# Residual trunk layer with mLSTM, causal pooling and squared-ReLU feed-forward

A Trainium2 kernel in Tile, and a series of changes to it. Each change is traced through the code, then its result is given.

The kernel projects 1,024 tokens in two halves of 512 and builds each product of `mm3` from three F32R matmuls over hi and lo parts, most of them made by `split`. A software clock (`later`, `tick`) interleaves the gate stages, the chunked mLSTM and the transposes with the projections. The output projection with the first layer norm leaves the tokens in `zp`, and the feed-forward then runs as jobs of seven block products per round and phase, followed by the second layer norm. Each tag owns a fixed number of slots; `bigp` and `gsp` are closed before `fq` opens, while `const`, `wp`, `rawp`, `zp` and `small` stay open to the end. Engines and DMAs are ordered by the tracked reads and writes of tiles and by slot releases, and `after` adds scheduling edges.

## The inputs

The reference program's inputs, by name, type and shape:

~~~text
x: float32 [1, 1024, 1024]
w_in: float32 [1, 1024, 2568]
b_gate: float32 [1, 8]
w_conv: float32 [1, 4, 1024]
hn_g: float32 [1, 512]
w_pool: float32 [1, 4, 128, 128]
pool_scale: float32 [1, 512]
w_out: float32 [1, 1024, 1024]
ln1_g: float32 [1, 1024]
ln1_b: float32 [1, 1024]
w_ff1: float32 [1, 1024, 4096]
w_ff2: float32 [1, 4096, 1024]
ln2_g: float32 [1, 1024]
ln2_b: float32 [1, 1024]
~~~

## The kernel

This version passes the check below.

~~~python
import math
from contextlib import ExitStack
import concourse.bass as bass
import concourse.tile as tile
from concourse import mybir
from concourse._compat import with_exitstack
from concourse.masks import make_identity
F32 = mybir.dt.float32
F32R = mybir.dt.float32r
I32 = mybir.dt.int32
AF = mybir.ActivationFunctionType
ALU = mybir.AluOpType
P = 128
ALPHA = 2.0 ** 0.25
EPS = 1e-5
NEG = -1.0e30
@with_exitstack
def trunk_layer(ctx: ExitStack, tc: tile.TileContext, x, w_in, b_gate, w_conv, hn_g,
                w_pool, pool_scale, w_out, ln1_g, ln1_b, w_ff1, w_ff2, ln2_g, ln2_b, out):
    nc = tc.nc
    pe, act, dve, pool, sp = nc.tensor, nc.scalar, nc.vector, nc.gpsimd, nc.sync
    x, out = x[0], out[0]
    w_in, b_gate, w_conv, hn_g = w_in[0], b_gate[0:1], w_conv[0], hn_g[0:1]
    w_pool, pool_scale, w_out = w_pool[0], pool_scale[0], w_out[0]
    w_ff1, w_ff2 = w_ff1[0], w_ff2[0]
    S, D = x.shape
    DFF = w_ff1.shape[1]
    KB = D // P
    NH = 4
    HT = 512
    TT = HT // P
    OQ, OK, OV, OO, OP = 0, 512, 1024, 1544, 2056
    const = ctx.enter_context(tc.tile_pool(name="const", bufs=1))
    wp = ctx.enter_context(tc.tile_pool(name="wp", bufs=14))
    rawp = ctx.enter_context(tc.tile_pool(name="rawp", bufs=6))
    zp = ctx.enter_context(tc.tile_pool(name="zp", bufs=8))
    small = ctx.enter_context(tc.tile_pool(name="small", bufs=2))
    ps_mm = ctx.enter_context(tc.tile_pool(name="ps_mm", bufs=4, space=bass.MemoryType.PSUM))
    ps_ml = ctx.enter_context(tc.tile_pool(name="ps_ml", bufs=2, space=bass.MemoryType.PSUM))
    ps_tr = ctx.enter_context(tc.tile_pool(name="ps_tr", bufs=2, space=bass.MemoryType.PSUM))
    dram = ctx.enter_context(tc.tile_pool(name="dram", bufs=2, space=bass.MemoryType.DRAM))
    early = ExitStack()
    bigp = early.enter_context(tc.tile_pool(name="bigp", bufs=39))
    gsp = early.enter_context(tc.tile_pool(name="gsp", bufs=1))
    cnt = [0]
    anchor = [None]
    def nm(s):
        cnt[0] += 1
        return f"{s}_{cnt[0]}"
    def big(shape, dt=F32, name="b"):
        return bigp.tile(shape, dt, tag="big", name=nm(name))
    def sml(shape, tag, bufs=2):
        return small.tile(shape, F32, tag=tag, name=nm(tag), bufs=bufs)
    def mmps(shape):
        return ps_mm.tile(shape, F32, tag="mm", name=nm("mm"))
    def mlps(shape):
        return ps_ml.tile(shape, F32, tag="ml", name=nm("ml"))
    def trps(shape):
        return ps_tr.tile(shape, F32, tag="tr", name=nm("tr"))
    def split(hi, lo, src):
        act.copy(hi, src)
        dve.tensor_tensor(lo, src, hi.bitcast(F32), ALU.subtract)
    def after(ins, anchor):
        tc.add_manual_dep(
            ins.ins, anchor.ins.name,
            mybir.DependencyInfo(mybir.DependencyClass.NoSync, mybir.DependencyReason.DATA),
            reason="start of the load")
    def wpiece(src, n, before=None):
        raw = rawp.tile([P, 2, n], F32, tag="raw", name=nm("raw"))
        sp.dma_start(raw, src)
        if before is not None:
            before()
        hi = wp.tile([P, 2, n], F32R, tag="w", name=nm("whi"))
        lo = wp.tile([P, 2, n], F32R, tag="w", name=nm("wlo"))
        split(hi, lo, raw)
        return hi, lo
    def wcols(w, c0, n, lo=0, hi=KB // 2, split_after=None):
        ps = []
        for i in range(lo, hi):
            src = w[2 * i * P:2 * (i + 1) * P, c0:c0 + n].rearrange("(two p) c -> p two c", p=P)
            ps.append(wpiece(src, n, split_after))
        return ps
    def mm3(ps, lh, ll, rh, rl, start, stop, grow=False):
        pe.matmul(ps, lhsT=lh, rhs=rh, start=start, stop=False, skip_group_check=grow)
        pe.matmul(ps, lhsT=lh, rhs=rl, start=False, stop=False, skip_group_check=grow)
        return pe.matmul(ps, lhsT=ll, rhs=rh, start=False, stop=stop, skip_group_check=grow)
    clock = [0]
    tasks = []
    def later(lag, fn):
        tasks.append((clock[0] + lag, len(tasks), fn))
    def tick(n=1):
        for _ in range(n):
            clock[0] += 1
            while True:
                due = [t for t in tasks if t is not None and t[0] <= clock[0]]
                if not due:
                    break
                t = min(due)
                tasks[t[1]] = None
                t[2]()
    ident = const.tile([P, P], F32, name="ident")
    make_identity(nc, ident)
    ones = const.tile([1, P], F32, name="ones")
    pool.memset(ones, 1.0)
    zcol = const.tile([16, 1], F32, name="zcol")
    pool.memset(zcol, 0.0)
    tri = const.tile([P, P], F32, name="tri")
    pool.memset(tri, 1.0)
    pool.affine_select(out=tri, in_=tri, pattern=[[1, P]], compare_op=ALU.is_ge, fill=0.0,
                       base=0, channel_multiplier=-1)
    mask = const.tile([P, P], F32, name="mask")
    pool.memset(mask, 0.0)
    pool.affine_select(out=mask, in_=mask, pattern=[[1, P]], compare_op=ALU.is_ge, fill=NEG,
                       base=0, channel_multiplier=-1)
    rcnt = const.tile([P, 16], F32, name="rcnt")
    for t in range(16):
        pool.memset(rcnt[:, t:t + 1], 1.0 / (t + 1))
    xraw = {}
    def load_x(jp, hc, parts=1):
        raw = rawp.tile([P, 2, 512], F32, tag="raw", name=nm("xraw"))
        n = 2 // parts
        for i in range(0, 2, n):
            sp.dma_start(raw[:, i:i + n, :], x[(2 * jp + i) * P:(2 * jp + i + n) * P, hc * 512:(hc + 1) * 512]
                         .rearrange("(two p) c -> p two c", p=P))
        xraw[jp, hc] = raw
    xT = {}
    def xT_alloc(hf):
        for kb in range(KB):
            if hf == 0:
                t = zp.tile([P, 2, HT], F32R, tag="z", name=nm("xT"))
            elif kb < 3:
                t = wp.tile([P, 2, HT], F32R, tag="w", name=nm("xT"))
            elif kb < 4:
                t = rawp.tile([P, 2, HT], F32R, tag="raw", name=nm("xT"))
            else:
                xT[hf, kb] = (big([P, HT], F32R, "xTh"), big([P, HT], F32R, "xTl"))
                continue
            xT[hf, kb] = (t[:, 0, :], t[:, 1, :])
    def x_transpose(hf, j, hc):
        raw = xraw[hf * 2 + j, hc]
        for kp in range(2 * hc, 2 * hc + 2):
            ps = trps([P, 2, 2, P])
            for b in range(2):
                for a in range(2):
                    kc = (2 * kp + a) % 4
                    pe.transpose(ps[:, a, b, :], raw[:, b, kc * P:(kc + 1) * P], ident)
            for a in range(2):
                hi, lo = xT[hf, 2 * kp + a]
                split(hi[:, 2 * j * P:(2 * j + 2) * P], lo[:, 2 * j * P:(2 * j + 2) * P],
                      ps[:, a].rearrange("p b t -> p (b t)"))
    xT_alloc(0)
    load_x(0, 0, 2)
    load_x(0, 1)
    with tc.manual_schedule(engines={mybir.EngineType.Activation, mybir.EngineType.DVE}):
        w_first = wcols(w_in, OO, 512, 0, 1, split_after=lambda: x_transpose(0, 0, 0))
        w_first += wcols(w_in, OO, 512, 1, 2, split_after=lambda: x_transpose(0, 0, 1))
    w_first += wcols(w_in, OO, 512, 2, 4)
    epsc = const.tile([P, 1], F32, name="epsc")
    pool.memset(epsc, EPS)
    bg = const.tile([P, 8], F32, name="bg")
    hng = big([P, 512], name="hng")
    prow = big([36, P], name="prow")
    pcol = const.tile([P, 36], F32, name="pcol")
    wpl = big([P, 4, P], name="wpl")
    wph, wpll = big([P, 4, P], F32R, "wph"), big([P, 4, P], F32R, "wpll")
    def load_small():
        for t, src in ((hng, hn_g.to_broadcast([P, 512])),
                       (prow[0:32, :], w_conv.rearrange("j (b p) -> (j b) p", p=P)),
                       (prow[32:36, :], pool_scale.rearrange("(b p) -> b p", p=P)),
                       (wpl, w_pool.rearrange("g c d -> c g d")),
                       (bg, b_gate.to_broadcast([P, 8]))):
            after(pool.dma_start(t, src), anchor[0])
    def small_parameters():
        ps = trps([P, 36])
        pe.transpose(ps, prow, ident[:36, :36])
        dve.tensor_copy(pcol, ps)
        split(wph, wpll, wpl)
    qkc = const.tile([P, 8, 3], F32, name="qkc")
    pc = const.tile([P, 4, 15], F32, name="pc")
    pool.memset(qkc, 0.0)
    pool.memset(pc, 0.0)
    mst = const.tile([1, 4], F32, name="mst")
    pool.memset(mst, 0.0)
    og, v1, qT, kT, gt, yTp, yTm = {}, {}, {}, {}, {}, {}, {}
    def o_evac(c, ps):
        if c < TT:
            og[c] = big([P, 512], name="og")
        else:
            if c % 2 == 0:
                og["pair"] = zp.tile([P, 2, 512], F32, tag="z", name=nm("og"))
            og[c] = og["pair"][:, c % 2, :]
        src = ps
        if c >= TT:
            act.copy(og[c], ps)
            src = og[c]
        def gate():
            act.activation(og[c], src, AF.Sigmoid)
            pool.tensor_tensor(og[c], og[c], hng, ALU.mult)
        if c < TT:
            gate()
        else:
            later(6, gate)
    def proj_o(hf):
        w = w_first if hf == 0 else wcols(w_in, OO, 512)
        for jp in range(TT // 2):
            js = (2 * jp, 2 * jp + 1)
            if hf == 0 and jp == 1:
                for hc in range(2):
                    load_x(1, hc)
                    x_transpose(0, 1, hc)
            pss = [mmps([P, 512]) for _ in js]
            for kb in range(KB):
                wh, wl = w[kb // 2]
                for j, ps in zip(js, pss):
                    s = slice(j * P, (j + 1) * P)
                    anchor[0] = mm3(ps, xT[hf, kb][0][:, s], xT[hf, kb][1][:, s],
                                    wh[:, kb % 2, :], wl[:, kb % 2, :], kb == 0, kb == KB - 1)
                if hf == 0 and jp == 0 and kb == 0:
                    load_small()
                if kb == 3:
                    tick()
            for j, ps in zip(js, pss):
                o_evac(hf * TT + j, ps)
            tick()
    def proj_vg(hf):
        w = wcols(w_in, OV, 520)
        gt[hf] = sml([P, TT, 8], "gt")
        for j in range(TT):
            c = hf * TT + j
            s = slice(j * P, (j + 1) * P)
            v1[c] = big([P, 4, 129], name="v1")
            pool.memset(v1[c][:, :, 128:129], 1.0)
            parts = ((0, 256), (256, 264))
            pss = [mmps([P, 264]) for _ in parts]
            for kb in range(KB):
                wh, wl = w[kb // 2]
                for ps, (c0, n) in zip(pss, parts):
                    mm3(ps[:, :n], xT[hf, kb][0][:, s], xT[hf, kb][1][:, s],
                        wh[:, kb % 2, c0:c0 + n], wl[:, kb % 2, c0:c0 + n], kb == 0, kb == KB - 1)
            for part, ps in enumerate(pss):
                act.copy(v1[c][:, 2 * part:2 * part + 2, 0:128],
                         ps[:, 0:256].rearrange("p (h d) -> p h d", d=P))
            dve.tensor_tensor(gt[hf][:, j, :], pss[1][:, 256:264], bg, ALU.add)
            tick()
    def chan_mm(hf, w, cbs):
        pss = [mmps([P, HT]) for _ in cbs]
        for kb in range(KB):
            wh, wl = w[kb // 2]
            for cb, ps in zip(cbs, pss):
                s = slice(cb * P, (cb + 1) * P)
                anchor[0] = mm3(ps, wh[:, kb % 2, s], wl[:, kb % 2, s], xT[hf, kb][0], xT[hf, kb][1],
                                kb == 0, kb == KB - 1)
            if kb == 3:
                tick()
        return pss
    def proj_qk(hf, which, w=None):
        w = w or wcols(w_in, (OQ, OK)[which], 512)
        dst = (qT, kT)[which]
        for j in range(TT):
            c = hf * TT + j
            if hf == 0:
                dst[c] = big([P, 4, P], name="qk")
            else:
                if which == 1:
                    qT["pair", c] = zp.tile([P, 2, 4, P], F32, tag="z", name=nm("qk"))
                dst[c] = qT["pair", c][:, which]
        for cp in (0, 2):
            for cb, ps in zip((cp, cp + 1), chan_mm(hf, w, (cp, cp + 1))):
                b = 4 * which + cb
                u = big([P, HT + 3], name="u")
                dve.tensor_copy(u[:, 0:3], qkc[:, b, :])
                act.copy(u[:, 3:], ps)
                if hf == 0:
                    dve.tensor_copy(qkc[:, b, :], u[:, HT:HT + 3])
                a = big([P, HT], name="cv")
                dve.tensor_scalar(a, u[:, 0:HT], pcol[:, b:b + 1], None, op0=ALU.mult)
                for j in range(1, 4):
                    dve.scalar_tensor_tensor(a, u[:, j:j + HT], pcol[:, 8 * j + b:8 * j + b + 1], a,
                                             op0=ALU.mult, op1=ALU.add)
                for j in range(TT):
                    act.activation(dst[hf * TT + j][:, cb, :], a[:, j * P:(j + 1) * P], AF.Silu)
            tick()
        return w
    def pool_mean(hf, g, ps):
        win = 2 << g
        u = big([P, HT + 15], name="pu")
        pool.tensor_copy(u[:, 0:15], pc[:, g, :])
        act.copy(u[:, 15:], ps)
        if hf == 0:
            pool.tensor_copy(pc[:, g, :], u[:, HT:HT + 15])
        sa = big([P, HT + 15], name="ps")
        dve.tensor_tensor(sa[:, 1:], u[:, 1:], u[:, :HT + 14], ALU.add)
        step = 2
        while step < win:
            sb = big([P, HT + 15], name="ps")
            lo = 2 * step - 1
            dve.tensor_tensor(sb[:, lo:], sa[:, lo:], sa[:, lo - step:HT + 15 - step], ALU.add)
            sa = sb
            step *= 2
        if hf == 0:
            tmp = sml([P, 16], "ptmp", 1)
            pool.tensor_tensor(tmp[:, :win], sa[:, 15:15 + win], rcnt[:, :win], ALU.mult)
            pool.tensor_tensor(tmp[:, :win], tmp[:, :win], u[:, 15:15 + win], ALU.subtract)
        d = sa[:, 15:]
        dve.scalar_tensor_tensor(d, d, 1.0 / win, u[:, 15:], op0=ALU.mult, op1=ALU.subtract)
        if hf == 0:
            pool.tensor_copy(d[:, :win], tmp[:, :win])
        dh, dl = big([P, HT], F32R, "dh"), big([P, HT], F32R, "dl")
        dve.tensor_copy(dh, d)
        dve.tensor_tensor(dl, d, dh.bitcast(F32), ALU.subtract)
        return dh, dl
    def pool_map(hf, g, dh, dl):
        yp = mlps([P, HT])
        mm3(yp, wph[:, g, :], wpll[:, g, :], dh, dl, True, True)
        sc = pcol[:, 32 + g:33 + g]
        yh, yl = big([P, HT], F32R, "yph"), big([P, HT], F32R, "ypl")
        act.activation(yh, yp, AF.Copy, scale=sc)
        dve.scalar_tensor_tensor(yl, yp, sc, yh.bitcast(F32), op0=ALU.mult, op1=ALU.subtract)
        yTp[hf, g] = (yh, yl)
    def proj_p(hf):
        w = wcols(w_in, OP, 512)
        for gp in (0, 2):
            for g, ps in zip((gp, gp + 1), chan_mm(hf, w, (gp, gp + 1))):
                d = pool_mean(hf, g, ps)
                later(4, lambda g=g, d=d: pool_map(hf, g, *d))
            tick()
    G = {}
    def gates_stages(hf):
        g8 = gt[hf]
        iv, fv = g8[:, :, 0:4], g8[:, :, 4:8]
        v3 = lambda t: t.rearrange("p (c h) -> p c h", h=4)
        af, u, lnu, t1 = (sml([P, 16], n, 1) for n in ("g_af", "g_u", "g_ln", "g_t1"))
        lf = sml([P, 16], "g_lf", 1)
        ab = sml([P, 2, 16], "g_ab")
        dve.scalar_tensor_tensor(v3(af), fv, -1.0, fv, op0=ALU.mult, op1=ALU.min)
        act.activation(af, af, AF.Exp)
        dve.tensor_scalar(u, af, 1.0, None, op0=ALU.add)
        act.activation(lnu, u, AF.Ln)
        dve.scalar_tensor_tensor(t1, u, -1.0, af, op0=ALU.add, op1=ALU.subtract)
        dve.reciprocal(u, u)
        dve.tensor_tensor(t1, t1, u, ALU.mult)
        dve.tensor_tensor(t1, lnu, t1, ALU.subtract)
        dve.scalar_tensor_tensor(v3(lf), fv, 0.0, v3(t1), op0=ALU.min, op1=ALU.subtract)
        yield
        pa = trps([P, 16])
        pe.matmul(pa, lhsT=tri, rhs=lf, start=True, stop=True)
        dve.tensor_copy(ab[:, 0, :], pa)
        dve.tensor_tensor(v3(ab[:, 1, :]), iv, v3(ab[:, 0, :]), ALU.subtract)
        yield
        pt = trps([16, 2, P])
        for i in range(2):
            pe.transpose(pt[:, i, :], ab[:, i, :], ident)
        abT = big([16, 2, P], name="g_abT")
        dve.tensor_copy(abT, pt)
        cm = big([16, P], name="g_cm")
        dve.tensor_tensor_scan(cm, zcol.to_broadcast([16, P]), abT[:, 1, :], -3.0e38, op0=ALU.add, op1=ALU.max)
        yield
        pr = trps([1, 2, 16])
        pe.transpose(pr[:, 0, :], abT[:, 0, P - 1:P], ident[:16, :16])
        pe.transpose(pr[:, 1, :], cm[:, P - 1:P], ident[:16, :16])
        row = sml([1, 2, 16], "g_row", 1)
        dve.tensor_copy(row, pr)
        dve.tensor_tensor(row[:, 1, :], row[:, 1, :], row[:, 0, :], ALU.add)
        m = sml([1, 20], "g_m", 1)
        gm = sml([1, 16], "g_gm", 1)
        dve.tensor_copy(m[:, 0:4], mst)
        for c in range(TT):
            s, s2 = slice(4 * c, 4 * c + 4), slice(4 * c + 4, 4 * c + 8)
            dve.tensor_tensor(gm[:, s], row[:, 0, s], m[:, s], ALU.add)
            dve.tensor_tensor(m[:, s2], gm[:, s], row[:, 1, s], ALU.max)
        dve.tensor_copy(mst, m[:, 16:20])
        rr = sml([1, 2, 16], "g_rr", 1)
        dve.tensor_tensor(rr[:, 0, :], row[:, 0, :], m[:, 4:20], ALU.subtract)
        dve.tensor_tensor(rr[:, 1, :], gm, m[:, 4:20], ALU.subtract)
        yield
        pb = trps([P, 2, 16])
        pe.matmul(pb.rearrange("p a b -> p (a b)"), lhsT=ones, rhs=rr.rearrange("p a b -> p (a b)"),
                  start=True, stop=True)
        so, ep = sml([P, 16], "g_so"), sml([P, 16], "g_ep")
        act.activation(so, pb[:, 1, :], AF.Exp)
        dve.tensor_tensor(ep, ab[:, 1, :], pb[:, 0, :], ALU.add)
        act.activation(ep, ep, AF.Exp)
        pm = trps([16, 1])
        pe.transpose(pm, m[:, 0:16], ident[:1, :1])
        mp = sml([16, 1], "g_mp", 1)
        dve.tensor_copy(mp, pm)
        gs = big([16, 2, P], name="g_gs")
        dve.tensor_scalar(gs[:, 0, :], cm, mp, -1.0, op0=ALU.max, op1=ALU.mult)
        act.activation(gs[:, 1, :], gs[:, 0, :], AF.Exp, bias=mp)
        th = big([16, P], name="g_th")
        dve.scalar_tensor_tensor(th, gs[:, 0, :], 0.5 * math.log(P), abT[:, 0, :],
                                 op0=ALU.add, op1=ALU.subtract)
        act.activation(th, th, AF.Exp)
        yield
        pth = trps([P, 16])
        pe.transpose(pth, th, ident[:16, :16])
        thr = sml([P, 16], "g_thr")
        dve.tensor_copy(thr, pth)
        dr = dram.tile([2, 16, P], F32, tag="bounce", name=nm("bounce"))
        act.dma_start(dr.rearrange("a r t -> r a t"), gs)
        G[hf] = dict(so=so, ep=ep, b=ab, thr=thr, dr=dr)
    def gates(hf):
        st = gates_stages(hf)
        for lag in (0, 2, 3, 5, 6, 8):
            later(lag, lambda: next(st, None))
    def rsqrt_eps(v, n):
        w, y, t = (sml([P, n], f"r{n}_{i}") for i in "wyt")
        dve.tensor_scalar(w, v, EPS, None, op0=ALU.add)
        dve.tensor_scalar(y.bitcast(I32), w.bitcast(I32), 1, None, op0=ALU.logical_shift_right)
        dve.tensor_scalar(y.bitcast(I32), y.bitcast(I32), -1, 0x5F3759DF, op0=ALU.mult, op1=ALU.add)
        dve.tensor_scalar(w, w, -0.5, None, op0=ALU.mult)
        for _ in range(3):
            if n == 1:
                dve.scalar_tensor_tensor(t, y, y, w, op0=ALU.mult, op1=ALU.mult)
            else:
                dve.tensor_tensor(t, y, y, ALU.mult)
                dve.tensor_tensor(t, t, w, ALU.mult)
            dve.scalar_tensor_tensor(y, t, 1.5, y, op0=ALU.add, op1=ALU.mult)
        return y
    C = big([P, 4, 129], name="C")
    def mlstm_stages(c):
        hf, j = divmod(c, TT)
        g = G[hf]
        last = c == S // P - 1
        ng = big([P, 4, P], name="ng")
        si = big([P, 4, P], name="si") if c else None
        for i, t in ((0, ng), (1, si))[:2 if c else 1]:
            src = g["dr"][i, 4 * j:4 * j + 4, :]
            sp.dma_start(t.rearrange("p h t -> p (h t)"),
                         src.rearrange("h t -> (h t)").unsqueeze(0).to_broadcast([P, 512]))
        pool.tensor_tensor(ng, ng, mask.unsqueeze(1).to_broadcast([P, 4, P]), ALU.add)
        for h in range(4):
            act.activation(ng[:, h, :], ng[:, h, :], AF.Exp, bias=g["b"][:, 1, 4 * j + h:4 * j + h + 1])
        yield
        q, k, v = qT[c], kT[c], v1[c]
        ps = mlps([P, 4, P])
        for h in range(4):
            pe.matmul(ps[:, h, :], lhsT=k[:, h, :], rhs=q[:, h, :], start=True, stop=True)
        dve.tensor_tensor(ng, ng, ps, ALU.mult)
        if c:
            pool.tensor_tensor(si, si, q, ALU.mult)
        if not last:
            pk = trps([P, 4, P])
            for h in range(4):
                pe.transpose(pk[:, h, :], k[:, h, :], ident)
            kt = big([P, 4, P], name="kt")
            act.copy(kt, pk)
            vs = big([P, 4, 129], name="vs")
            pool.tensor_tensor(vs, v, g["ep"][:, 4 * j:4 * j + 4].unsqueeze(2).to_broadcast([P, 4, 129]),
                               ALU.mult)
        yield
        o = big([P, 4, 129], name="o")
        for hp in range(2):
            po = mlps([P, 2, 129])
            for i in range(2):
                h = 2 * hp + i
                if c:
                    pe.matmul(po[:, i, :], lhsT=si[:, h, :], rhs=C[:, h, :], start=True, stop=False)
                pe.matmul(po[:, i, :], lhsT=ng[:, h, :], rhs=v[:, h, :], start=(c == 0), stop=True)
            act.copy(o[:, 2 * hp:2 * hp + 2, :], po)
        if not last:
            for hp in range(2):
                pcl = mlps([P, 2, 129])
                for i in range(2):
                    h = 2 * hp + i
                    pe.matmul(pcl[:, i, :], lhsT=kt[:, h, :], rhs=vs[:, h, :], start=True, stop=True)
                if c == 0:
                    dve.tensor_copy(C[:, 2 * hp:2 * hp + 2, :], pcl)
                else:
                    for i in range(2):
                        h = 2 * hp + i
                        dve.scalar_tensor_tensor(C[:, h, :], C[:, h, :],
                                                 g["so"][:, 4 * j + h:4 * j + h + 1], pcl[:, i, :],
                                                 op0=ALU.mult, op1=ALU.add)
        r, st, mv, w = sml([P, 4], "n_r"), sml([P, 4, 6], "n_st"), sml([P, 4, 2], "n_mv"), sml([P, 4], "n_w")
        den = o[:, :, 128]
        dve.scalar_tensor_tensor(r, den, -1.0, den, op0=ALU.mult, op1=ALU.max)
        dve.tensor_tensor(r, r, g["thr"][:, 4 * j:4 * j + 4], ALU.max)
        dve.reciprocal(r, r)
        for h in range(4):
            dve.bn_stats(st[:, h, :], o[:, h, 0:128])
            dve.bn_aggr(mv[:, h, :], st[:, h, :])
        dve.tensor_tensor(w, mv[:, :, 1], r, ALU.mult)
        dve.tensor_tensor(w, w, r, ALU.mult)
        w = rsqrt_eps(w, 4)
        dve.tensor_tensor(w, w, r, ALU.mult)
        y = big([P, 4, P], name="y")
        for h in range(4):
            dve.tensor_scalar(y[:, h, :], o[:, h, 0:128], mv[:, h, 0:1], w[:, h:h + 1],
                              op0=ALU.subtract, op1=ALU.mult)
        dve.tensor_tensor(y.rearrange("p h d -> p (h d)"), y.rearrange("p h d -> p (h d)"), og[c], ALU.mult)
        yield
        pt = trps([P, 4, P])
        for h in range(4):
            pe.transpose(pt[:, h, :], y[:, h, :], ident)
        yh, yl = big([P, 4, P], F32R, "ymh"), big([P, 4, P], F32R, "yml")
        split(yh, yl, pt)
        yTm[c] = (yh, yl)
    def mlstm(hf):
        for i in range(TT):
            st = mlstm_stages(hf * TT + i)
            for lag in (max(2 * i - 2, 0), 2 * i + (i == 0), 2 * i + 2, min(2 * i + 5, 10)):
                later(lag, lambda st=st: next(st, None))
    def ln_stats(t, n, tag):
        return sml([P, n, 2, 6], f"{tag}_st{n}"), sml([P, n, 2], f"{tag}_mv{n}")
    def ln_rsqrt(v, n):
        s, w, t = (sml([P, n], f"l{n}_{i}") for i in "swt")
        act.activation(s, v, AF.Sqrt, bias=epsc)
        dve.tensor_scalar(w, v, EPS, -0.5, op0=ALU.add, op1=ALU.mult)
        dve.reciprocal(s, s)
        if n == 1:
            dve.scalar_tensor_tensor(t, s, s, w, op0=ALU.mult, op1=ALU.mult)
        else:
            dve.tensor_tensor(t, s, s, ALU.mult)
            dve.tensor_tensor(t, t, w, ALU.mult)
        dve.scalar_tensor_tensor(s, t, 1.5, s, op0=ALU.add, op1=ALU.mult)
        return s
    def ln_apply(zt, mv, i, r, gs, b):
        shift = sml([P, 1], "l_sh", 4)
        dve.scalar_tensor_tensor(shift, mv[:, i, 0:1], -1.0, r, op0=ALU.mult, op1=ALU.mult)
        act.activation(zt, zt, AF.Identity, scale=r, bias=shift)
        if len(gs) == 1:
            dve.tensor_tensor(zt, zt, gs[0], ALU.mult)
        else:
            for e in range(2):
                dve.tensor_tensor(zt[:, e, :], zt[:, e, :], gs[e], ALU.mult)
        pool.dma_start(zt.rearrange("p e c -> p (e c)"), b.to_broadcast([P, 1024]), accum_op=ALU.add)
    z = {}
    zt, ln1 = {}, {}
    def out_proj(e, gs):
        w = wcols(w_out, e * 512, 512)
        if e == 1:
            first_weights()
        for cp in range(0, S // P, 2):
            xr = rawp.tile([P, 2, 512], F32, tag="raw", name=nm("xres"))
            sp.dma_start(xr, x[cp * P:(cp + 2) * P, e * 512:(e + 1) * 512].rearrange("(two p) c -> p two c", p=P))
            pss = [mmps([P, 512]) for _ in range(2)]
            for n, kb in enumerate((4, 5, 6, 7, 0, 1, 2, 3)):
                wh, wl = w[kb // 2]
                for c, ps in zip((cp, cp + 1), pss):
                    hf, j = divmod(c, TT)
                    if kb >= 4:
                        lh, ll = (t[:, j * P:(j + 1) * P] for t in yTp[hf, kb - 4])
                    else:
                        lh, ll = (t[:, kb, :] for t in yTm[c])
                    mm3(ps, lh, ll, wh[:, kb % 2, :], wl[:, kb % 2, :], n == 0, n == KB - 1)
                if n == 3:
                    tick()
            if e == 0:
                ln1[cp] = (small.tile([P, 2, 2, 6], F32, tag="l1_st", name=nm("l1_st"), bufs=4),
                           sml([P, 2, 2], "l1_mv"))
            st, mv = ln1[cp]
            for i, ps in enumerate(pss):
                c = cp + i
                if e == 0:
                    zt[c] = zp.tile([P, 2, 512], F32, tag="z", name=nm("z"))
                    for d in range(2):
                        z[c, d] = zt[c][:, d, :]
                dve.scalar_tensor_tensor(z[c, e], xr[:, i, :], ALPHA, ps, op0=ALU.mult, op1=ALU.add)
                dve.bn_stats(st[:, i, e, :], z[c, e])
            if e == 1:
                for i in range(2):
                    dve.bn_aggr(mv[:, i, :], st[:, i])
                late = cp % TT == 2
                if late:
                    for i, d in ((0, 0), (0, 1), (1, 0), (1, 1)):
                        zs = z[cp + i, d]
                        dve.scalar_tensor_tensor(zs, zs, mv[:, i, 0:1], gs[d], op0=ALU.subtract, op1=ALU.mult)
                r = ln_rsqrt(mv[:, :, 1], 2)
                for i in range(2):
                    if late:
                        for d in range(2):
                            zs = z[cp + i, d]
                            dve.scalar_tensor_tensor(zs, zs, r[:, i:i + 1], gs[2 + d], op0=ALU.mult, op1=ALU.add)
                    else:
                        ln_apply(zt[cp + i], mv, i, r[:, i:i + 1], gs[:2], ln1_b)
            if e == 1 and cp % TT == 2:
                x1_later(cp // TT)
            tick()
    xq = {}
    def x1_transpose(hf, kbs, alloc, start=None):
        for kb in kbs:
            if kb % 2 == 0:
                xq[kb // 4, hf, kb % 4 // 2] = alloc()
            t = xq[kb // 4, hf, kb % 4 // 2]
            ps = trps([P, TT, P])
            for j in range(TT):
                t0 = pe.transpose(ps[:, j, :], z[hf * TT + j, kb // 4][:, (kb % 4) * P:(kb % 4 + 1) * P], ident)
                if start is not None:
                    after(t0, start)
            act.copy(t[:, kb % 2, :], ps.rearrange("p j t -> p (j t)"))
    def x_second(j):
        for hc in range(2):
            load_x(2 + j, hc)
        if j == 0:
            xT_alloc(1)
        later(1, lambda: x_transpose(1, j, 0))
        later(1, lambda: x_transpose(1, j, 1))
    def rawt(name):
        return rawp.tile([P, 2, 512], F32, tag="raw", name=nm(name))
    def x1_later(hf):
        if hf == 0:
            for i, lag in enumerate((3, 3, 4, 4)):
                later(lag, lambda i=i: x1_transpose(0, (2 * i, 2 * i + 1), lambda: rawt("x1")))
            later(4, first_tokens)
            later(5, lambda: first_weights(2))
    def quad(name="q"):
        return fq.tile([P, 2, 512], F32, tag="q", name=nm(name))
    def opnd(t):
        hi = wp.tile([P, 2, 512], F32R, tag="w", name=nm("oh"))
        lo = wp.tile([P, 2, 512], F32R, tag="w", name=nm("ol"))
        split(hi, lo, t)
        return hi, lo
    NR = DFF // 1024
    C2 = range(2)
    flip = [0]
    def aux():
        flip[0] ^= 1
        return (mlps, trps)[flip[0]]([P, 512])
    banks = [lambda: mmps([P, 512]), aux]
    def product(L, R, ps, first, outer="k", ms=range(4)):
        steps = [(p, kk) for p in C2 for kk in C2]
        its = [(s, m) for s in steps for m in ms] if outer == "k" else \
            [(s, m) for m in ms for s in steps]
        for (p, kk), m in its:
            s = slice(m * P, (m + 1) * P)
            anchor[0] = mm3(ps[m], L[p][0][:, kk, s], L[p][1][:, kk, s], R[p][0][:, kk, :], R[p][1][:, kk, :],
                            first and p == 0 and kk == 0, p == 1 and kk == 1, not first)
    WQ1 = {1: ((0, 0),), 7: ((0, 0), (1, 0)), 5: ((1, 0), (1, 1)), 6: ((1, 0), (1, 1), (0, 0)),
           3: ((1, 0), (1, 1), (0, 0), (0, 1)), 2: ((0, 1),), 4: ((1, 1),)}
    WQ2 = {1: ((0, 0),), 5: ((0, 0), (0, 1)), 6: ((0, 0), (0, 1), (1, 1)),
           4: ((0, 0), (0, 1), (1, 1), (1, 0)), 3: ((1, 1),), 7: ((1, 1), (0, 1)), 2: ((1, 0),)}
    def w_source(r, ph, q, p):
        if ph == 0:
            f, k = q
            return w_ff1[k * 512 + p * 256:k * 512 + (p + 1) * 256,
                         r * 1024 + f * 512:r * 1024 + (f + 1) * 512].rearrange("(two p) c -> p two c", p=P)
        f, d = q
        r0 = r * 1024 + f * 512 + p * 256
        return w_ff2[r0:r0 + 256, d * 512:(d + 1) * 512].rearrange("(two p) c -> p two c", p=P)
    grown = {}
    def weights(r, ph, i, hold):
        parts = (WQ1, WQ2)[ph][i]
        for p in C2:
            t, have = grown.pop((r, ph, parts[:-1], p), (None, 0)) if len(parts) > 1 else (None, 0)
            if t is None:
                t = quad("w")
                load = sp.dma_start(t, w_source(r, ph, parts[0], p))
                if hold:
                    after(load, anchor[0])
                have = 1
            for q in parts[have:]:
                pool.dma_start(t, w_source(r, ph, q, p), accum_op=ALU.add)
            grown[r, ph, parts, p] = (t, len(parts))
    def operands(r, ph, i):
        return [opnd(grown[r, ph, (WQ1, WQ2)[ph][i], p][0]) for p in C2]
    ORDER = ((1, 5, 6, 3, 7, 2, 4), (1, 2, 5, 6, 3, 7, 4))
    CHAIN = {1: 0, 6: 0, 7: 0, 4: 0, 2: 1, 5: 1, 3: 1}
    FIRST = (1, 2, 5)
    jobs = [(r, ph, i) for r in range(NR) for ph in C2
            for i in ORDER[(r, ph) in ((0, 0), (NR - 1, 1))]]
    xs = {}
    xt = {}
    XSRC = {1: (0, 0), 2: (1, 0), 6: (0, 0), 5: "t1", 7: (0, 1), 3: (1, 1), 4: (1, 0)}
    def x_sums(i, p):
        b11, b12, b21, b22 = (xq.get((k, t, p)) for k in C2 for t in C2)
        if i == 5:
            xt[p] = rawt("xt")
            dve.tensor_tensor(xt[p], b11, b12, ALU.subtract)
        elif i == 6:
            dve.scalar_tensor_tensor(b11, xt[p], -1.0, b22, op0=ALU.mult, op1=ALU.subtract)
        elif i == 7:
            dve.tensor_tensor(b12, b22, b12, ALU.subtract)
        elif i == 4:
            dve.scalar_tensor_tensor(b21, b11, -1.0, b21, op0=ALU.mult, op1=ALU.subtract)
    def x_right(r, i):
        res = []
        for p in C2:
            if r == 0:
                x_sums(i, p)
                t = xt[p] if i == 5 else xq[(*XSRC[i], p)]
                res.append(opnd(t))
                d = dram.tile([P, 2, 512], F32, tag=f"xs{i}{p}", name=nm("xs"), bufs=1)
                pool.dma_start(d, t)
                xs[i, p] = d
            else:
                t = rawt("xs")
                after(sp.dma_start(t, xs[i, p]), anchor[0])
                res.append(opnd(t))
        return res
    H = {}
    def h_left(i):
        res = []
        for p in C2:
            if i == 5:
                H["s", p] = quad("hs")
                dve.tensor_tensor(H["s", p], H[1, 0, p], H[1, 1, p], ALU.subtract)
                dve.tensor_tensor(H[1, 0, p], H[0, 0, p], H[1, 0, p], ALU.subtract)
            elif i == 6:
                dve.tensor_tensor(H[0, 0, p], H["s", p], H[0, 0, p], ALU.subtract)
            elif i == 3:
                dve.tensor_tensor(H["s", p], H[0, 0, p], H[0, 1, p], ALU.add)
            key = {1: (0, 0), 5: "s", 6: (0, 0), 3: "s", 7: (1, 0), 2: (0, 1), 4: (1, 1)}[i]
            res.append(opnd(H["s", p] if key == "s" else H[(*key, p)]))
        return res
    firsts = {}
    def first_weights(i=1):
        firsts[i] = []
        for p in C2:
            t = rawt("w")
            sp.dma_start(t, w_source(0, 0, WQ1[i][0], p))
            firsts[i].append(opnd(t))
    def first_tokens():
        firsts["x"] = x_right(0, 1)
    def prep(n):
        r, ph, i = jobs[n]
        if n == 0:
            L, R = firsts[1], firsts["x"]
        elif n == 1:
            L, R = firsts[2], x_right(r, i)
        elif ph == 0:
            L, R = operands(r, ph, i), x_right(r, i)
        else:
            L, R = h_left(i), operands(r, ph, i)
        k = n + 1 + (n == 0)
        if n != 1 and k < len(jobs):
            weights(*jobs[k], n > 0)
        return L, R
    def evict1(i, ps):
        for m in range(4):
            p, mm = divmod(m, 2)
            if i in (1, 6, 5):
                key = {1: (0, 0), 6: (1, 0), 5: (1, 1)}[i]
                if mm == 0:
                    H[(*key, p)] = quad("h")
                act.copy(H[(*key, p)][:, mm, :], ps[m])
            elif i in (2, 7, 3):
                t = H[(*{2: (0, 0), 7: (1, 1), 3: (1, 0)}[i], p)]
                dve.tensor_tensor(t[:, mm, :], t[:, mm, :], ps[m], ALU.add)
                if mm:
                    dve.scalar_tensor_tensor(t, t, 0.0, t, op0=ALU.min if i == 7 else ALU.max, op1=ALU.mult)
            else:
                if mm == 0:
                    H[0, 1, p] = quad("h")
                t = H[0, 1, p]
                act.activation(t[:, mm, :], ps[m], AF.Relu, scale=-1.0)
                if mm:
                    dve.tensor_tensor(t, t, t, ALU.mult)
    def evict2(i, ps, r):
        t, d, sign = {1: (0, 0, 1), 2: (0, 0, 1), 6: (0, 1, -1), 3: (0, 1, 1), 5: (1, 1, 1), 7: (1, 1, -1),
                      4: (1, 0, 1)}[i]
        op = ALU.add if sign == 1 else ALU.subtract
        final = r == NR - 1 and i in (2, 3, 7, 4)
        for j in range(4):
            c = t * 4 + j
            zs = z[c, d]
            if final:
                if c not in ln2:
                    ln2[c] = sml([P, 8], "l2_sum", 8)
                dve.scalar_tensor_tensor(zs, ps[j], float(sign), zs, op0=ALU.mult, op1=ALU.add,
                                         accum_out=ln2[c][:, d:d + 1])
                if i in (3, 4):
                    finish(c)
            elif r == 0 and i in (1, 6, 5, 4):
                dve.scalar_tensor_tensor(zs, zs, ALPHA, ps[j], op0=ALU.mult, op1=op)
            else:
                dve.tensor_tensor(zs, zs, ps[j], op)
    ln2, gb2 = {}, []
    def finish(c):
        q = ln2[c]
        neg, ss, s, w, u, shift = (q[:, k:k + 1] for k in range(2, 8))
        zf, (g, b) = zt[c], gb2
        dve.tensor_scalar(neg, q[:, 0:1], q[:, 1:2], -1.0 / 1024, op0=ALU.add, op1=ALU.mult)
        act.activation(quad("sq"), zf, AF.Square, bias=neg, accum_out=ss)
        if c >= 5:
            dve.scalar_tensor_tensor(zf, zf, neg, g, op0=ALU.add, op1=ALU.mult)
        act.activation(s, ss, AF.Sqrt, bias=epsc, scale=1.0 / 1024)
        dve.tensor_scalar(w, ss, -0.5 / 1024, -0.5 * EPS, op0=ALU.mult, op1=ALU.add)
        dve.reciprocal(s, s)
        dve.scalar_tensor_tensor(u, s, s, w, op0=ALU.mult, op1=ALU.mult)
        dve.scalar_tensor_tensor(s, u, 1.5, s, op0=ALU.add, op1=ALU.mult)
        if c < 5:
            dve.tensor_tensor(shift, neg, s, ALU.mult)
            act.activation(zf, zf, AF.Identity, scale=s, bias=shift)
            dve.tensor_tensor(zf, zf, g, ALU.mult)
            pool.dma_start(zf, b, accum_op=ALU.add)
            sp.dma_start(out[c * P:(c + 1) * P, :], zf.rearrange("p e c -> p (e c)"))
            return
        for e in C2:
            dve.scalar_tensor_tensor(z[c, e], z[c, e], s, b[:, e, :], op0=ALU.mult, op1=ALU.add)
            (act if c == 7 else pool if c == 5 else sp).dma_start(out[c * P:(c + 1) * P, e * 512:(e + 1) * 512], z[c, e])
    proj_o(0)
    small_parameters()
    proj_p(0)
    proj_vg(0)
    gates(0)
    later(1, lambda: x_second(0))
    later(3, lambda: x_second(1))
    proj_qk(0, 0)
    w_k = proj_qk(0, 1)
    proj_qk(1, 1, w_k)
    later(1, lambda: mlstm(0))
    proj_vg(1)
    gates(1)
    proj_o(1)
    proj_qk(1, 0)
    later(1, lambda: mlstm(1))
    proj_p(1)
    gs1 = [gsp.tile([P, 512], F32, name=f"lngb{e}") for e in range(4)]
    for e in range(4):
        src = (ln1_g, ln1_b)[e // 2][0:1, e % 2 * 512:(e % 2 + 1) * 512]
        after(pool.dma_start(gs1[e], src.to_broadcast([P, 512])), anchor[0])
    out_proj(0, gs1)
    out_proj(1, gs1)
    early.close()
    fq = ctx.enter_context(tc.tile_pool(name="fq", bufs=21, reuse_waits="tile"))
    ready = prep(0)
    open_ps = {}
    for n, (r, ph, i) in enumerate(jobs):
        L, R = ready
        if n + 1 < len(jobs) and n != 1:
            ready = prep(n + 1)
        which = CHAIN[i]
        if i in FIRST:
            open_ps[which] = [banks[which ^ ph]() for _ in range(4)]
        ps = open_ps[which]
        if (r, ph, i) == (NR - 1, 1, 5):
            for v in (ln2_g, ln2_b):
                t = quad("lngb")
                after(pool.dma_start(t.rearrange("p e c -> p (e c)"), v.to_broadcast([P, 1024])), anchor[0])
                gb2.append(t)
        fin = r == NR - 1 and ph == 1 and i in (2, 3, 7, 4)
        if n == 1:
            product(L, R, ps, True, "k", (0, 2))
            x1_transpose(1, range(KB), lambda: quad("x1"), anchor[0])
            ready = prep(2)
            product(L, R, ps, True, "k", (1, 3))
        else:
            product(L, R, ps, i in FIRST, "m" if fin else "k")
        if ph == 0:
            evict1(i, ps)
        else:
            evict2(i, ps, r)
_INS = ["x", "w_in", "b_gate", "w_conv", "hn_g", "w_pool", "pool_scale", "w_out",
        "ln1_g", "ln1_b", "w_ff1", "w_ff2", "ln2_g", "ln2_b"]
def kernel(**inputs):
    import numpy as _np
    import concourse.bacc as _bacc
    from concourse.bass_utils import run_bass_kernel_spmd as _run
    nc = _bacc.Bacc("TRN2", target_bir_lowering=False, num_devices=1)
    arrays, args = {}, []
    for name in _INS:
        a = _np.ascontiguousarray(inputs[name])
        arrays[f"in_{name}_dram"] = a
        args.append(nc.dram_tensor(f"in_{name}_dram", a.shape, mybir.dt.from_np(a.dtype),
                                   kind="ExternalInput").ap())
    shape = tuple(inputs["x"].shape)
    args.append(nc.dram_tensor("out_0_dram", shape, F32, kind="ExternalOutput").ap())
    with tile.TileContext(nc) as tc:
        trunk_layer(tc, *args)
    r = _run(nc, [arrays], core_ids=[0])
    return r.results[0]["out_0_dram"]
~~~

## The check

Each version is built for the chip and then run in the instruction-level simulator with its race detector on. The run must end, and the outputs must be finite and agree with the reference within bounds. A version can fail by a data race (a PSUM bank conflict among them), a semaphore race, a deadlock, NaN or inf, wrong values, a read of memory that it has not written, or a refusal by the build. The simulator fills memory that was never written with NaN and refuses most reads of bytes that still belong to an earlier tile. Tile gives a tile its slot at its first write; tiles of one tag take their slots in the order in which the code first writes them, while other ready work may be reordered; a deadlock over slots is found when the kernel is built.

## Change 1, to the kernel above

~~~diff
--- before.py
+++ after.py
@@ -329,8 +329,8 @@
         g8 = gt[hf]
         iv, fv = g8[:, :, 0:4], g8[:, :, 4:8]
         v3 = lambda t: t.rearrange("p (c h) -> p c h", h=4)
-        af, u, lnu, t1 = (sml([P, 16], n, 1) for n in ("g_af", "g_u", "g_ln", "g_t1"))
-        lf = sml([P, 16], "g_lf", 1)
+        af, u, lnu, t1 = (sml([P, 16], n) for n in ("g_af", "g_u", "g_ln", "g_t1"))
+        lf = sml([P, 16], "g_lf")
         ab = sml([P, 2, 16], "g_ab")
         dve.scalar_tensor_tensor(v3(af), fv, -1.0, fv, op0=ALU.mult, op1=ALU.min)
         act.activation(af, af, AF.Exp)
@@ -358,18 +358,18 @@
         pr = trps([1, 2, 16])
         pe.transpose(pr[:, 0, :], abT[:, 0, P - 1:P], ident[:16, :16])
         pe.transpose(pr[:, 1, :], cm[:, P - 1:P], ident[:16, :16])
-        row = sml([1, 2, 16], "g_row", 1)
+        row = sml([1, 2, 16], "g_row")
         dve.tensor_copy(row, pr)
         dve.tensor_tensor(row[:, 1, :], row[:, 1, :], row[:, 0, :], ALU.add)
-        m = sml([1, 20], "g_m", 1)
-        gm = sml([1, 16], "g_gm", 1)
+        m = sml([1, 20], "g_m")
+        gm = sml([1, 16], "g_gm")
         dve.tensor_copy(m[:, 0:4], mst)
         for c in range(TT):
             s, s2 = slice(4 * c, 4 * c + 4), slice(4 * c + 4, 4 * c + 8)
             dve.tensor_tensor(gm[:, s], row[:, 0, s], m[:, s], ALU.add)
             dve.tensor_tensor(m[:, s2], gm[:, s], row[:, 1, s], ALU.max)
         dve.tensor_copy(mst, m[:, 16:20])
-        rr = sml([1, 2, 16], "g_rr", 1)
+        rr = sml([1, 2, 16], "g_rr")
         dve.tensor_tensor(rr[:, 0, :], row[:, 0, :], m[:, 4:20], ALU.subtract)
         dve.tensor_tensor(rr[:, 1, :], gm, m[:, 4:20], ALU.subtract)
         yield
@@ -382,7 +382,7 @@
         act.activation(ep, ep, AF.Exp)
         pm = trps([16, 1])
         pe.transpose(pm, m[:, 0:16], ident[:1, :1])
-        mp = sml([16, 1], "g_mp", 1)
+        mp = sml([16, 1], "g_mp")
         dve.tensor_copy(mp, pm)
         gs = big([16, 2, P], name="g_gs")
         dve.tensor_scalar(gs[:, 0, :], cm, mp, -1.0, op0=ALU.max, op1=ALU.mult)
~~~

The change gives ten gate tags in gates_stages, g_af, g_u, g_ln, g_t1, g_lf, g_row, g_m, g_gm, g_rr and g_mp, two buffers each instead of one. Two things are to be checked: whether the enlarged small pool still fits in SBUF beside wp, rawp, zp, bigp and gsp, and whether the state carried in mst from gates(0) to gates(1) stays ordered.

Sizes count per partition, in whole 32-byte units, and a `[1, 16]` tile reserves its bytes on every partition. Before the diff `const` takes 2,752 bytes, `wp` 14 × 4,160 = 58,240 and `rawp` 6 × 4,160 = 24,960, since `proj_vg` loads 520 columns. `zp` takes 32,768, `small` 3,328, and `bigp` 39 × 2,112 = 82,368, sized by the 527 columns of `pu`. The sum is 204,416.

The Trainium skill's page "SBUF — State Buffer" leaves 208 KiB, or 212,992 bytes, so no more than 8,576 remain. `gsp` opens after these and needs four tiles of 2,048, or 8,192; the spare is no more than 384. The second buffers add 5 × 64, then 128 for `g_row`, 96 for `g_m`, 64 for `g_gm`, 128 for `g_rr` and 32 for `g_mp`: 768 bytes. `gsp` no longer fits.

`mst` is one `const` tile. `dve.tensor_copy(mst, m[:, 16:20])` of `gates(0)` precedes `dve.tensor_copy(m[:, 0:4], mst)` of `gates(1)`, a tracked read after write, so the state stays ordered. The build refuses `gsp` for space.

Verdict: the build refuses it.

Result: the version was refused by the build.

~~~text
ValueError: Not enough space for pool "gsp" with 8 kb per partition, max_allocated=0 in MemoryType.SB. There was 7.46875 kb per partition left
  Pool allocated at kernel.py:44
  line 860, in kernel: trunk_layer(tc, *args)
~~~

## Change 2, to the kernel above

~~~diff
--- before.py
+++ after.py
@@ -329,8 +329,8 @@
         g8 = gt[hf]
         iv, fv = g8[:, :, 0:4], g8[:, :, 4:8]
         v3 = lambda t: t.rearrange("p (c h) -> p c h", h=4)
-        af, u, lnu, t1 = (sml([P, 16], n, 1) for n in ("g_af", "g_u", "g_ln", "g_t1"))
-        lf = sml([P, 16], "g_lf", 1)
+        af, u, lnu, t1 = (sml([P, 16], n) for n in ("g_af", "g_u", "g_ln", "g_t1"))
+        lf = sml([P, 16], "g_lf")
         ab = sml([P, 2, 16], "g_ab")
         dve.scalar_tensor_tensor(v3(af), fv, -1.0, fv, op0=ALU.mult, op1=ALU.min)
         act.activation(af, af, AF.Exp)
@@ -358,11 +358,11 @@
         pr = trps([1, 2, 16])
         pe.transpose(pr[:, 0, :], abT[:, 0, P - 1:P], ident[:16, :16])
         pe.transpose(pr[:, 1, :], cm[:, P - 1:P], ident[:16, :16])
-        row = sml([1, 2, 16], "g_row", 1)
+        row = sml([1, 2, 16], "g_row")
         dve.tensor_copy(row, pr)
         dve.tensor_tensor(row[:, 1, :], row[:, 1, :], row[:, 0, :], ALU.add)
-        m = sml([1, 20], "g_m", 1)
-        gm = sml([1, 16], "g_gm", 1)
+        m = sml([1, 20], "g_m")
+        gm = sml([1, 16], "g_gm")
         dve.tensor_copy(m[:, 0:4], mst)
         for c in range(TT):
             s, s2 = slice(4 * c, 4 * c + 4), slice(4 * c + 4, 4 * c + 8)
~~~

The change gives g_af, g_u, g_ln, g_t1, g_lf, g_row, g_m and g_gm two buffers each and leaves g_rr and g_mp with one. Two things are to be checked: whether gates(1) can take the single g_rr and g_mp slots without a cycle of waits, and whether the enlarged small pool fits in SBUF beside the other open pools.

`rr` is written by two DVE subtractions and read last by the matmul into `pb`. `mp` is written by `dve.tensor_copy(mp, pm)` and read by the `dve.tensor_scalar` into `gs[:, 0, :]` and the exponential with `bias=mp`. `gates(0)` places its six pieces at lags 0 to 8, and the three `proj_qk` calls behind it tick 4 times each, 12 in all. Every half-0 reader therefore stands in the code before `gates(1)` is called and needs only half-0 values, so both single slots come free without a cycle.

Per partition, in 32-byte units, the pools open before `gsp` took 2,752 (`const`), 58,240 (`wp`), 24,960 (`rawp`), 32,768 (`zp`), 3,328 (`small`) and 39 × 2,112 = 82,368 (`bigp`): 204,416 bytes. The diff adds 5 × 64 for the `[P, 16]` tags, 128 for `g_row`, 96 for `g_m` and 64 for `g_gm`, which is 608, giving 205,024. Of 208 KiB, 212,992 bytes, no more than 7,968 remain. `gsp` needs four `[P, 512]` tiles, 8,192 bytes, so the build refuses that pool.

Verdict: the build refuses it.

Result: the version was refused by the build.

~~~text
ValueError: Not enough space for pool "gsp" with 8 kb per partition, max_allocated=0 in MemoryType.SB. There was 7.625 kb per partition left
  Pool allocated at kernel.py:44
  line 860, in kernel: trunk_layer(tc, *args)
~~~

## Change 3, to the kernel above

~~~diff
--- before.py
+++ after.py
@@ -645,9 +645,7 @@
             t, have = grown.pop((r, ph, parts[:-1], p), (None, 0)) if len(parts) > 1 else (None, 0)
             if t is None:
                 t = quad("w")
-                load = sp.dma_start(t, w_source(r, ph, parts[0], p))
-                if hold:
-                    after(load, anchor[0])
+                sp.dma_start(t, w_source(r, ph, parts[0], p))
                 have = 1
             for q in parts[have:]:
                 pool.dma_start(t, w_source(r, ph, q, p), accum_op=ALU.add)
~~~

The change removes the NoSync edge that, past the first call, placed each first weight load in weights() behind the matmul in anchor[0]. Two things are to be checked: whether every fq slot such a load takes is freed by work that waits on nothing queued behind that load on SP, and whether the accumulating pool.dma_start calls into t still follow the load that fills it.

In code order `fq` holds at most eight `H` tiles, two `H["s", p]`, two weight sets of two, two `lngb` and one `sq`: 17 of 21 slots. In the first round the four `x1` quads meet at most six `H` and four weight tiles, 14. A load therefore always finds a slot that is unused or whose readers all stand earlier in the code. Those readers are `split`, sums, the squarings in `evict1` and Pool DMAs. A `split` in `prep(n + 1)` may need a `wp` slot, since two jobs want 16 of 14, but `product` of job n frees it with operands already loaded. No later load, `xs` read or store on SP feeds that chain.

The load and each `pool.dma_start(t, w_source(r, ph, q, p), accum_op=ALU.add)` write the same `t`. That overlap is tracked, so Pool waits for the load's completion semaphore, the order which the Trainium skill's page "DMA: Bandwidth & Descriptors" requires of an accumulating DMA. The removed edge named a PE matmul and carried none of this. `operands` reads `t` behind its last accumulate.

Verdict: it passes the check.

Result: the version passed the check.

## Change 4, to the kernel above

~~~diff
--- before.py
+++ after.py
@@ -585,9 +585,7 @@
             t = xq[kb // 4, hf, kb % 4 // 2]
             ps = trps([P, TT, P])
             for j in range(TT):
-                t0 = pe.transpose(ps[:, j, :], z[hf * TT + j, kb // 4][:, (kb % 4) * P:(kb % 4 + 1) * P], ident)
-                if start is not None:
-                    after(t0, start)
+                pe.transpose(ps[:, j, :], z[hf * TT + j, kb // 4][:, (kb % 4) * P:(kb % 4 + 1) * P], ident)
             act.copy(t[:, kb % 2, :], ps.rearrange("p j t -> p (j t)"))
     def x_second(j):
         for hc in range(2):
~~~

The change drops the NoSync edge from the transposes in x1_transpose to start, so the second-half transposes are no longer tied to job 1's matmuls. Two things are to be checked: whether the ps_tr slots shared with aux() are still released without a cycle wherever the transposes are scheduled, and whether each transpose still reads z after its layer norm has finished.

Job 1 has `CHAIN[2]` equal to 1, so its banks come from `aux()`, whose first call flips to `trps`: `ps[0]` and `ps[2]` lie in `ps_tr`, the other two in `ps_ml`. `product(L, R, ps, True, "k", (0, 2))` first-writes both `ps_tr` slots ahead of the eight `x1_transpose` tiles, so the slot order alone puts the transposes behind a finished bank. That bank is freed by the add in `evict1` that reads `ps[m]`. The add needs the bank's matmuls and `H[0, 0, p]` from job 0; job 1's operands are `firsts[2]` and `x_right(0, 2)`, first-half data. Each transpose tile is then freed by `act.copy` into a `quad("x1")`, when at most 8 of 21 `fq` slots are taken. No wait returns to the transposes.

`z[c, d]` is a view of `zt[c]`. For chunks 4 and 5 `ln_apply` writes it on ACT and DVE and by an accumulating DMA; for 6 and 7 two DVE operations write it. Each transpose reads those bytes, so tracked read-after-write waits cover every writer, and `evict2` waits behind the transposes. The dropped edge named a matmul that never touches `z`.

Verdict: it passes the check.

Result: the version passed the check.

## Change 5, to the kernel above

~~~diff
--- before.py
+++ after.py
@@ -40,7 +40,7 @@
     ps_tr = ctx.enter_context(tc.tile_pool(name="ps_tr", bufs=2, space=bass.MemoryType.PSUM))
     dram = ctx.enter_context(tc.tile_pool(name="dram", bufs=2, space=bass.MemoryType.DRAM))
     early = ExitStack()
-    bigp = early.enter_context(tc.tile_pool(name="bigp", bufs=39))
+    bigp = early.enter_context(tc.tile_pool(name="bigp", bufs=38))
     gsp = early.enter_context(tc.tile_pool(name="gsp", bufs=1))
     cnt = [0]
     anchor = [None]
@@ -329,8 +329,8 @@
         g8 = gt[hf]
         iv, fv = g8[:, :, 0:4], g8[:, :, 4:8]
         v3 = lambda t: t.rearrange("p (c h) -> p c h", h=4)
-        af, u, lnu, t1 = (sml([P, 16], n, 1) for n in ("g_af", "g_u", "g_ln", "g_t1"))
-        lf = sml([P, 16], "g_lf", 1)
+        af, u, lnu, t1 = (sml([P, 16], n) for n in ("g_af", "g_u", "g_ln", "g_t1"))
+        lf = sml([P, 16], "g_lf")
         ab = sml([P, 2, 16], "g_ab")
         dve.scalar_tensor_tensor(v3(af), fv, -1.0, fv, op0=ALU.mult, op1=ALU.min)
         act.activation(af, af, AF.Exp)
@@ -358,18 +358,18 @@
         pr = trps([1, 2, 16])
         pe.transpose(pr[:, 0, :], abT[:, 0, P - 1:P], ident[:16, :16])
         pe.transpose(pr[:, 1, :], cm[:, P - 1:P], ident[:16, :16])
-        row = sml([1, 2, 16], "g_row", 1)
+        row = sml([1, 2, 16], "g_row")
         dve.tensor_copy(row, pr)
         dve.tensor_tensor(row[:, 1, :], row[:, 1, :], row[:, 0, :], ALU.add)
-        m = sml([1, 20], "g_m", 1)
-        gm = sml([1, 16], "g_gm", 1)
+        m = sml([1, 20], "g_m")
+        gm = sml([1, 16], "g_gm")
         dve.tensor_copy(m[:, 0:4], mst)
         for c in range(TT):
             s, s2 = slice(4 * c, 4 * c + 4), slice(4 * c + 4, 4 * c + 8)
             dve.tensor_tensor(gm[:, s], row[:, 0, s], m[:, s], ALU.add)
             dve.tensor_tensor(m[:, s2], gm[:, s], row[:, 1, s], ALU.max)
         dve.tensor_copy(mst, m[:, 16:20])
-        rr = sml([1, 2, 16], "g_rr", 1)
+        rr = sml([1, 2, 16], "g_rr")
         dve.tensor_tensor(rr[:, 0, :], row[:, 0, :], m[:, 4:20], ALU.subtract)
         dve.tensor_tensor(rr[:, 1, :], gm, m[:, 4:20], ALU.subtract)
         yield
@@ -382,7 +382,7 @@
         act.activation(ep, ep, AF.Exp)
         pm = trps([16, 1])
         pe.transpose(pm, m[:, 0:16], ident[:1, :1])
-        mp = sml([16, 1], "g_mp", 1)
+        mp = sml([16, 1], "g_mp")
         dve.tensor_copy(mp, pm)
         gs = big([16, 2, P], name="g_gs")
         dve.tensor_scalar(gs[:, 0, :], cm, mp, -1.0, op0=ALU.max, op1=ALU.mult)
~~~

The change reduces bigp from 39 to 38 buffers and gives ten gate tags in gates_stages two buffers instead of one. Two things are to be checked: whether the pools open together with small fit in SBUF at the new sizes, and whether 38 slots let every big tile be first written in code order without waiting on a release that depends on it.

A `big` slot is 2,112 bytes per partition, set by `[P, HT + 15]`, and the ten second buffers add 768. The pools open together shrink by 1,344 bytes, so they fit.

In `proj_qk(0, 1)` the Silu of block 0 first-writes the four `kT` tiles. When block 1 fills its `u`, `big` holds `hng`, 4 `og`, 4 `v1`, 4 `qT`, 4 `kT`, `wph`, `wpll`, 8 `yTp` tiles, 8 half-1 `xT` tiles, `abT`, `cm` and `u`: 38. `a` needs a 39th slot.

`u` is read by the operations that write `a`. `kT` gets block 1 from `a`, and `qT` waits for score matmuls over `kT`. `cm` and `abT` wait for `gs` and `th`, `big` tiles behind `a`; `og`, `v1`, `wph` and `wpll` wait for `mlstm(0)` and `pool_map(1, ...)`, which also need later `big` tiles. `hng`, `xT` and `yTp` need later projections, yet the two banks of blocks 2 and 3 and the first two of `proj_qk(1, 1, w_k)` fill all four `ps_mm` slots, each awaiting a `u` behind `a`. Every release waits on `a`: deadlock.

Verdict: it deadlocks.

Result: the version deadlocked.

~~~text
DeadlockException: Deadlock detected!
Tile wlo_253_1531 (needed by I-1533, InstTensorTensor from kernel.py::62) is waiting for a slot of tag 'w' of pool 'wp' (bufs=14); all of that tag's slots are held by whi_190_1148, whi_193_1154, whi_196_1160, whi_199_1166, whi_249_1524, whi_252_1530, wlo_191_1149, wlo_194_1155, wlo_197_1161, wlo_200_1167, wlo_250_1525, xT_153_921, xT_154_922, xT_155_923.
Tile raw_305_1892 (needed by I-1893, InstDMACopy from kernel.py::70) is waiting for a slot of tag 'raw' of pool 'rawp' (bufs=6); all of that tag's slots are held by raw_251_1528, raw_254_1534, raw_257_1540, raw_299_1880, raw_302_1886, xT_156_924.
[cut]
~~~

## Change 6, on top of change 3

~~~diff
--- before.py
+++ after.py
@@ -60,10 +60,10 @@
     def split(hi, lo, src):
         act.copy(hi, src)
         dve.tensor_tensor(lo, src, hi.bitcast(F32), ALU.subtract)
-    def after(ins, anchor):
+    def after(ins, anchor, wait=False):
         tc.add_manual_dep(
             ins.ins, anchor.ins.name,
-            mybir.DependencyInfo(mybir.DependencyClass.NoSync, mybir.DependencyReason.DATA),
+            mybir.DependencyInfo(mybir.DependencyClass.Sync if wait else mybir.DependencyClass.NoSync, mybir.DependencyReason.DATA),
             reason="start of the load")
     def wpiece(src, n, before=None):
         raw = rawp.tile([P, 2, n], F32, tag="raw", name=nm("raw"))
@@ -358,18 +358,18 @@
         pr = trps([1, 2, 16])
         pe.transpose(pr[:, 0, :], abT[:, 0, P - 1:P], ident[:16, :16])
         pe.transpose(pr[:, 1, :], cm[:, P - 1:P], ident[:16, :16])
-        row = sml([1, 2, 16], "g_row", 1)
+        row = sml([1, 2, 16], "g_row")
         dve.tensor_copy(row, pr)
         dve.tensor_tensor(row[:, 1, :], row[:, 1, :], row[:, 0, :], ALU.add)
-        m = sml([1, 20], "g_m", 1)
-        gm = sml([1, 16], "g_gm", 1)
+        m = sml([1, 20], "g_m")
+        gm = sml([1, 16], "g_gm")
         dve.tensor_copy(m[:, 0:4], mst)
         for c in range(TT):
             s, s2 = slice(4 * c, 4 * c + 4), slice(4 * c + 4, 4 * c + 8)
             dve.tensor_tensor(gm[:, s], row[:, 0, s], m[:, s], ALU.add)
             dve.tensor_tensor(m[:, s2], gm[:, s], row[:, 1, s], ALU.max)
         dve.tensor_copy(mst, m[:, 16:20])
-        rr = sml([1, 2, 16], "g_rr", 1)
+        rr = sml([1, 2, 16], "g_rr")
         dve.tensor_tensor(rr[:, 0, :], row[:, 0, :], m[:, 4:20], ALU.subtract)
         dve.tensor_tensor(rr[:, 1, :], gm, m[:, 4:20], ALU.subtract)
         yield
@@ -618,8 +618,8 @@
         flip[0] ^= 1
         return (mlps, trps)[flip[0]]([P, 512])
     banks = [lambda: mmps([P, 512]), aux]
-    def product(L, R, ps, first, outer="k", ms=range(4)):
-        steps = [(p, kk) for p in C2 for kk in C2]
+    STEPS = [(p, kk) for p in C2 for kk in C2]
+    def product(L, R, ps, first, outer="k", ms=range(4), steps=STEPS):
         its = [(s, m) for s in steps for m in ms] if outer == "k" else \
             [(s, m) for m in ms for s in steps]
         for (p, kk), m in its:
@@ -645,7 +645,9 @@
             t, have = grown.pop((r, ph, parts[:-1], p), (None, 0)) if len(parts) > 1 else (None, 0)
             if t is None:
                 t = quad("w")
-                sp.dma_start(t, w_source(r, ph, parts[0], p))
+                load = sp.dma_start(t, w_source(r, ph, parts[0], p))
+                if hold is not None:
+                    after(load, hold, True)
                 have = 1
             for q in parts[have:]:
                 pool.dma_start(t, w_source(r, ph, q, p), accum_op=ALU.add)
@@ -722,7 +724,7 @@
             L, R = h_left(i), operands(r, ph, i)
         k = n + 1 + (n == 0)
         if n != 1 and k < len(jobs):
-            weights(*jobs[k], n > 0)
+            weights(*jobs[k], ends[n - 3] if 3 <= n <= 6 else None)
         return L, R
     def evict1(i, ps):
         for m in range(4):
@@ -812,8 +814,8 @@
     out_proj(1, gs1)
     early.close()
     fq = ctx.enter_context(tc.tile_pool(name="fq", bufs=21, reuse_waits="tile"))
+    open_ps, ends = {}, []
     ready = prep(0)
-    open_ps = {}
     for n, (r, ph, i) in enumerate(jobs):
         L, R = ready
         if n + 1 < len(jobs) and n != 1:
@@ -829,12 +831,14 @@
                 gb2.append(t)
         fin = r == NR - 1 and ph == 1 and i in (2, 3, 7, 4)
         if n == 1:
-            product(L, R, ps, True, "k", (0, 2))
+            product(L, R, ps, True, "k", (1, 3), STEPS[:3])
             x1_transpose(1, range(KB), lambda: quad("x1"), anchor[0])
             ready = prep(2)
-            product(L, R, ps, True, "k", (1, 3))
+            product(L, R, ps, True, "k", (1, 3), STEPS[3:])
+            product(L, R, ps, True, "k", (0, 2))
         else:
             product(L, R, ps, i in FIRST, "m" if fin else "k")
+        ends.append(anchor[0])
         if ph == 0:
             evict1(i, ps)
         else:
~~~

The change double-buffers g_row, g_m, g_gm and g_rr, holds some weight loads with Sync edges to ends, and splits job 1's product around x1_transpose, banks 1 and 3 first. Two things are to be checked: whether the enlarged small pool fits in SBUF, and whether the new ps_tr write order and the Sync waits leave every slot a release free of cycles.

Per partition, in 32-byte units, the version it starts from has 2,752 bytes in `const`, 14 × 4,160 in `wp`, 6 × 4,160 in `rawp`, 32,768 in `zp`, 3,328 in `small` and 39 × 2,112 in `bigp`: 204,416. Of 208 KiB, 212,992 bytes, no more than 8,576 remain, and `gsp`, opened after them, needs 4 × 2,048 = 8,192. The spare is no more than 384. The diff adds 128 for `g_row`, 96 for `g_m` (80 rounded up), 64 for `g_gm` and 128 for `g_rr`: 416. No more than 8,160 remain, so `gsp` cannot be placed.

In job 1, banks 1 and 3 lie in `ps_ml`, so the eight `x1_transpose` tiles now pass through the two `ps_tr` slots first, each freed by `act.copy` into a `quad("x1")`; `ps[0]` and `ps[2]` follow. The Sync waits name `ends[n - 3]`, the last matmul of a job four before the one whose weights are loaded, and that matmul reads nothing of the load. Neither makes a cycle. The build stops at the space for `gsp`.

Verdict: the build refuses it.

Result: the version was refused by the build.

~~~text
ValueError: Not enough space for pool "gsp" with 8 kb per partition, max_allocated=0 in MemoryType.SB. There was 7.8125 kb per partition left
  Pool allocated at kernel.py:44
  line 862, in kernel: trunk_layer(tc, *args)
~~~
